# A change to a kernel

A Trainium2 kernel in Tile. Each change is traced through the code before it is run; then its result is given, and at the end why.

## The inputs

From the reference program:

~~~python
D_MODEL = 1024
BATCH = 1
SEQ = 512
DEPTH = 1
CHUNK = 64
N_MEM = 256
HEAD_DIM = 64
FOX_HEADS = 8
CHUNK_HEADS = 8
FOX_WIDTH = FOX_HEADS * HEAD_DIM
CHUNK_WIDTH = CHUNK_HEADS * HEAD_DIM
IN_COLS = 3 * FOX_WIDTH + FOX_HEADS + 3 * CHUNK_WIDTH
Q_BLOCK = 128
LEFT_CHUNKS = 8
REL_CLIP = 128
NUM_REL = CHUNK + REL_CLIP
MEM_HEADS = 4
MEM_HEAD_DIM = D_MODEL // MEM_HEADS
D_FF = -(-8 * D_MODEL // 768) * 256
EPS = 1e-6
NEG_INF = -1e30
N_MIXERS = 3
ATTN_GROUPS = ((128, 1), (512, 4), (2048, 16))
ATTN_N_GROUPS = len(ATTN_GROUPS)
ATTN_HEADS_PER_GROUP = 8
ATTN_HEAD_DIM = 64
ATTN_BLOCK = 128
ATTN_GROUP_WIDTH = ATTN_HEADS_PER_GROUP * ATTN_HEAD_DIM
ATTN_IN_WIDTH = ATTN_N_GROUPS * 3 * ATTN_GROUP_WIDTH
CONV_CHANNELS = D_MODEL
CONV_WIDTH = 31
HGRN_EXPAND = 128
HGRN_HEADS = D_MODEL // HGRN_EXPAND
HGRN_KEY_DIM = HGRN_HEADS * HGRN_EXPAND
HGRN_HEAD_V = D_MODEL // HGRN_HEADS
HGRN_VALUE_DIM = HGRN_HEADS * HGRN_HEAD_V
HGRN_CHUNK = 64
FFN_HIDDEN = 2816
def setup_inputs(seed=0):
    out = dict(first_inputs(seed))
    for name, value in second_inputs(seed + 1).items():
        if name != "x":
            out[name + "_2"] = value
    return out
def setup_inputs(seed=0):
    import zlib
    import numpy as np
    out = dict(_drawn_inputs(seed))
    spreads = {}
    factors = {'mixer_norm_2': 8.0,
     'ffn_norm_2': 6.859,
     'attn_q_gain_2': 8.0,
     'attn_k_gain_2': 8.0,
     'ffn_conv_b_2': 7.098}
    for name, (base, spread) in spreads.items():
        noise = np.random.default_rng([zlib.crc32(name.encode()), seed]).standard_normal(out[name].shape)
        drawn = base * np.exp(spread * noise) if base else spread * noise
        out[name] = __import__('jax').numpy.asarray(drawn.astype(out[name].dtype))
    for name, factor in factors.items():
        out[name] = (out[name] * factor).astype(out[name].dtype)
    return out
~~~

## The kernel

This version passes the check below. Parts that the changes do not touch are left out, as marked.

~~~python
from contextlib import ExitStack
import concourse.bass as bass
import concourse.tile as tile
from concourse import mybir
F32 = mybir.dt.float32
F32R = mybir.dt.float32r
AF = mybir.ActivationFunctionType
ALU = mybir.AluOpType
AX = mybir.AxisListType.X
PSUM = bass.MemoryType.PSUM
DRAM = bass.MemoryType.DRAM
S, D, FF, M = 512, 1024, 2816, 256
NT = S // 128
KD = D // 128
NFF = FF // 128
EPS = 1e-6
NEG = -1e30
BIG = 3.0e38
TABLES = "natural_log_exp_and_others"
C_ID, C_CAUS, C_TRI, C_BAND, C_RES, C_END = 0, 128, 256, 768, 1024, 1152
UNIT = 1056
RATE, RATE1 = 1.0, 1.0
SKEW = 1
RATE2, DELAY = 0.4, 12
ORDER = (1, 4, 4)
class Pair:
    def __init__(self, hi, lo):
        self.hi, self.lo = hi, lo
    def __getitem__(self, key):
        return Pair(self.hi[key], self.lo[key])
class Feeder:
    def __init__(self):
        self.work, self.due = [], 0.0
    def add(self, *generators):
        self.work.extend(generators)
    def step(self, rate=1.0):
        self.due += rate
        while self.due >= 1.0:
            self.due -= 1.0
            if not self.one():
                self.due = 0.0
    def one(self):
        while self.work:
            try:
                next(self.work[0])
                return True
            except StopIteration:
                self.work.pop(0)
        return False
    def drain(self, keep=0):
        while len(self.work) > keep:
            self.one()
class Ahead:
    def __init__(self, makers, ahead):
        self.makers, self.ahead, self.ready = list(makers), ahead, []
    def get(self):
        while self.makers and len(self.ready) <= self.ahead:
            self.ready.append(self.makers.pop(0)())
        return self.ready.pop(0)
class Kernel:
    def __init__(self, tc, args, out):
        self.tc, self.nc, self.a, self.out = tc, tc.nc, args, out
    def mm3(self, ps, lhs, rhs, first, last):
        mm = self.nc.tensor.matmul
        mm(ps, lhs.hi, rhs.hi, start=first, stop=False)
        mm(ps, lhs.hi, rhs.lo, start=False, stop=False)
        mm(ps, lhs.lo, rhs.hi, start=False, stop=last)
    def split(self, pair, src):
        self.nc.scalar.activation(pair.hi, src, AF.Copy)
        self.nc.vector.tensor_sub(pair.lo, src, pair.hi.bitcast(F32))
    def split_scaled(self, pair, src, scale):
        self.nc.scalar.activation(pair.hi, src, AF.Copy, scale=scale)
        self.nc.vector.scalar_tensor_tensor(
            pair.lo, src, scale, pair.hi.bitcast(F32), op0=ALU.mult, op1=ALU.subtract
        )
    def weights(self, parts, kt, n, pools=None):
        nc = self.nc
        raw = self.wraw.tile([128, UNIT], F32, tag="wr", name="wr")
        ph, pl = pools or (self.whi, self.wlo)
        hi = ph.tile([128, UNIT], F32R, tag="wh", name="wh")
        lo = pl.tile([128, UNIT], F32R, tag="wl", name="wl")
        view = lambda t: t[:, : kt * n].rearrange("p (k n) -> p k n", k=kt)
        for c, w, src in parts:
            nc.sync.dma_start(view(raw)[:, :, c : c + w], src)
        self.split(Pair(hi[:, : kt * n], lo[:, : kt * n]), raw[:, : kt * n])
        return Pair(view(hi), view(lo))
    def wcols(self, name, c0, n=128, k0=0, kt=KD, pools=None):
        src = self.a[name].rearrange("(k p) n -> p k n", p=128)[:, k0 : k0 + kt, c0 : c0 + n]
        return self.weights([(0, n, src)], kt, n, pools)
    def rstd(self, ss, n, k=1, more=None):
        nc = self.nc
        r = self.tiny.tile([128, 4 * k], F32, tag=f"r{k}", name="r")
        v, y0, t, y = (r[:, i * k : (i + 1) * k] for i in range(4))
        if more is None:
            nc.vector.tensor_scalar(v, ss, 1.0 / n, EPS, op0=ALU.mult, op1=ALU.add)
        else:
            nc.vector.tensor_scalar(v, ss, more, EPS, op0=ALU.add, op1=ALU.add)
        nc.scalar.activation(t, v, AF.Ln)
        nc.scalar.activation(y0, t, AF.Exp, scale=-0.5)
        nc.vector.tensor_mul(t, y0, y0)
        nc.vector.tensor_mul(t, t, v)
        nc.vector.tensor_scalar(t, t, -0.5, 1.5, op0=ALU.mult, op1=ALU.add)
        nc.vector.tensor_mul(y, y0, t)
        return y
    def square(self, x, ss, n=0):
        self.nc.scalar.activation(self.junk[n], x, AF.Square, scale=D**-0.5, accum_out=ss)
    def parts(self, name):
        return self.tiny.tile([128, NT, 2], F32, tag=name, name=name, bufs=2)
    def gain(self, name):
        g = self.gpool.tile([128, D], F32, tag="g", name="g")
        self.nc.gpsimd.dma_start(g, self.a[name].to_broadcast([128, D]))
        return g
    def turn(self, x, g, y, hT, t):
        nc = self.nc
        for q in range(2):
            xs = self.xpool.tile([128, 512], F32, tag="xs", name="xs")
            c = slice(512 * q, 512 * q + 512)
            nc.vector.scalar_tensor_tensor(xs, x[:, c], y, g[:, c], op0=ALU.mult, op1=ALU.mult)
            ps = self.bank("t", (128, 4, 128))
            for k in range(4):
                nc.tensor.transpose(ps[:, k, :], xs[:, k * 128 : k * 128 + 128], self.ident)
            self.split(hT[:, 4 * q : 4 * q + 4, t * 128 : (t + 1) * 128], ps)
    def pre(self, x, g, hT, t):
        ss = self.tiny.tile([128, 2], F32, tag="ss", name="ss")
        for c in range(2):
            self.square(x[:, c * 512 : (c + 1) * 512], ss[:, c : c + 1])
        self.turn(x, g, self.rstd(ss[:, 0:1], 1, more=ss[:, 1:2]), hT, t)
    def next_stage(self, hT, gn, res, ss):
        nc, sx = self.nc, ss if res is None else self.parts("sx")
        def add(t):
            y = self.rstd(ss[:, t, 0:1], 1, more=ss[:, t, 1:2])
            for c in range(2):
                h = slice(512 * c, 512 * c + 512)
                nc.vector.scalar_tensor_tensor(
                    self.x[:, t, h], self.gained(t)[:, h], y, res(t)[:, h], op0=ALU.mult, op1=ALU.add
                )
                self.square(self.x[:, t, h], sx[:, t, c : c + 1], 1)
        def turn(t):
            y = self.rstd(sx[:, t, 0:1], 1, more=sx[:, t, 1:2])
            self.turn(self.x[:, t, :], gn, y, hT, t)
        for t in range(NT + SKEW):
# ... lines 142 to 145 left out
    def bank(self, tag="mm", shape=(128, 512)):
        return self.psum[tag].tile(list(shape), F32, tag=tag, name=tag)
    def lin_t(self, w, hT, ps, n0=0, n1=S):
        for k in range(KD):
            self.mm3(ps[:, n0:n1], w[:, k, :], hT[:, k, n0:n1], k == 0, k == KD - 1)
    def out_proj(self, lhs, kt, name, row0, evac, last=8, pools=None, at=None, between=None, halves=(0, 1)):
        for c in halves:
            acc = [self.bank() for _ in range(NT)]
            units = list(range(0, kt, 2))
            tail = units[len(units) - last // 2 :] if c else []
            def block(t, k0, w):
                for k in range(k0, min(k0 + 2, kt)):
                    self.mm3(acc[t], lhs(k, t), w[:, k - k0, :], k == 0, k == kt - 1)
            for k0 in units[: len(units) - len(tail)]:
                if c == 0 and k0 == at:
                    between()
# ... lines 162 to 165 left out
            for t in range(NT):
                for k0, w in ws:
                    block(t, k0, w)
                evac(c, t, acc[t])
    def stack_q(self, q1, q2, ps, i, scale):
        nc = self.nc
        own, oth = (slice(0, 64), slice(64, 128))[:: 1 if i == 0 else -1]
        scale = scale if isinstance(scale, float) else scale[own]
        nc.scalar.activation(q1[own], ps[own], AF.Copy, scale=scale)
        nc.scalar.activation(q2[oth], ps[own], AF.Copy, scale=scale)
        nc.vector.scalar_tensor_tensor(
            q2[own], ps[own], scale, q1[own].bitcast(F32), op0=ALU.mult, op1=ALU.subtract
        )
        nc.gpsimd.tensor_scalar(
            q1[oth], q2[own].bitcast(F32), 1.0, 1.0, op0=ALU.mult, op1=ALU.mult
        )
    def stack_k(self, kk, ps, i, scale):
        nc = self.nc
        own, oth = (slice(0, 64), slice(64, 128))[:: 1 if i == 0 else -1]
        scale = scale if isinstance(scale, float) else scale[own]
        nc.scalar.activation(kk[own], ps[own], AF.Copy, scale=scale)
        nc.vector.scalar_tensor_tensor(
            kk[oth], ps[own], scale, kk[own].bitcast(F32), op0=ALU.mult, op1=ALU.subtract
        )
    def qk(self, dst, q1, q2, kk, c0, c1):
        self.nc.tensor.matmul(dst, q1, kk[:, c0:c1], start=True, stop=False)
        self.nc.tensor.matmul(dst, q2, kk[:, c0:c1], start=False, stop=True)
    def pv(self, dst, v, pt, first, last):
        self.nc.tensor.matmul(dst, v, pt.hi, start=first, stop=False)
        self.nc.tensor.matmul(dst, v, pt.lo, start=False, stop=last)
    def merge(self, pool, acc, o, i, r=1):
        nc = self.nc
        rows = slice(64 * i, 64 * i + 64)
        t = pool.tile([128, S], F32, tag="tmp", name="tmp")
        nc.scalar.activation(t[rows], acc[64:128], AF.Copy)
        out, a, b = o[rows], acc[0:64], t[rows]
        if r > 1:
            out = out.rearrange("p (m r) -> p r m", r=r)
            a, b = (x.rearrange("p (r m) -> p r m", r=r) for x in (a, b))
        nc.vector.tensor_add(out, a, b)
    def normed(self, kt=KD):
        return Pair(
            self.hpool.tile([128, kt, S], F32R, tag="hh", name="hh"),
            self.hpool.tile([128, kt, S], F32R, tag="hl", name="hl"),
        )
    def run(self, stop=99):
        with ExitStack() as ctx:
            tc, nc = self.tc, self.nc
            pool = lambda name, bufs, **kw: ctx.enter_context(
                tc.tile_pool(name=name, bufs=bufs, **kw)
            )
            self.const = pool("const", 1)
            self.tiny = pool("tiny", 8)
            self.wraw, self.whi, self.wlo = pool("wraw", 3), pool("whi", 4), pool("wlo", 4)
            self.hpool = pool("hpool", 1)
            self.dram = pool("dram", 1, space=DRAM)
            self.pstack = ExitStack()
            ctx.callback(lambda: self.pstack.close())
            self.c = self.const.tile([128, C_END], F32, name="c")
            nc.scalar.dma_start(self.c, self.a["consts"])
            self.junk = [
                self.const.tile([128, 512], mybir.dt.bfloat16, name=f"junk{n}") for n in range(2)
            ]
            self.ident = self.c[:, C_ID : C_ID + 128]
            self.ones = self.const.tile([128, 2], F32, name="ones")
            nc.vector.memset(self.ones, 1.0)
            nc.scalar.preload_act_table_set(TABLES)
            for n, stage in enumerate((self.mixer, self.memory, self.ffn1, self.dilated, self.ffn2)):
                if n < stop:
                    with ExitStack() as self.stage:
                        stage(ctx)
            if stop < 5 and stop != 1:
                for t in range(NT):
                    nc.sync.dma_start(self.out[t * 128 : (t + 1) * 128, :], self.x[:, t, :])
    def right(self, name, bufs, stack=None):
        return (stack or self.stage).enter_context(
            self.tc.tile_pool(name=name, bufs=bufs, side="right", reuse_waits="tile")
        )
    def use_banks(self, **banks):
        self.pstack.close()
        self.psum = {
            tag: self.pstack.enter_context(
                self.tc.tile_pool(name=f"ps_{tag}", bufs=n, space=PSUM, reuse_waits="tile")
            )
            for tag, n in banks.items()
        }
    def norms(self, stack, xs=2):
        self.gpool = stack.enter_context(self.tc.tile_pool(name="g", bufs=2, reuse_waits="tile"))
        self.xpool = stack.enter_context(self.tc.tile_pool(name="xs", bufs=xs, reuse_waits="tile"))
    def mixer(self, ctx):
        tc, nc, a, const = self.tc, self.nc, self.a, self.const
        hT = self.normed()
        self.use_banks(mm=3, o=1, s=2, t=2)
        gcol = const.tile([128, 8], F32, name="gcol")
        bf = const.tile([128, 8], F32, name="bf")
        lf = const.tile([128, NT, 8], F32, name="lf")
        rel_d = self.dram.tile([8, 128, 640], F32, name="rel_d")
        negc_d = self.dram.tile([8, S], F32, name="negc_d")
        keep = ExitStack()
        one = self.right("one", 1, keep)
        with ExitStack() as st:
            self.norms(st)
            g = self.gain("g_mix_pre")
            xs = []
            for t in range(NT):
                x = self.xpool.tile([128, D], F32, tag="x", name="x", bufs=4)
                nc.sync.dma_start(x, a["x"][t * 128 : (t + 1) * 128, :])
                xs.append(x)
            for t in range(NT):
                self.pre(xs[t], g, hT, t)
            nc.gpsimd.dma_start(gcol, a["g_out"])
            nc.gpsimd.dma_start(bf, a["b_fgate"].to_broadcast([128, 8]))
            ext = self.gpool.tile([8, 640], F32, name="ext")
            nc.gpsimd.dma_start(ext[:, 383:575], a["rel_rev"])
            nc.vector.tensor_copy(ext[:, 0:383], ext[:, 383:384].to_broadcast([8, 383]))
            nc.vector.tensor_copy(ext[:, 575:640], ext[:, 574:575].to_broadcast([8, 65]))
            nc.gpsimd.dma_start(rel_d, ext.unsqueeze(1).to_broadcast([8, 128, 640]))
        oT = Pair(one.tile([128, 8, S], F32R, name="oTh"), one.tile([128, 8, S], F32R, name="oTl"))
        rs = []
        with ExitStack() as st:
            vpool, qk, bp, pp, tp, op, sqp = (
# ... lines 287 to 289 left out
            w_in = a["w_in"].rearrange("(k p) n -> p k n", p=128)
            feed = Feeder()
            cols = ((0, 512, 1024), (1544, 2056, 2568))
            order = [("v", 0, 0), ("h", 0, 0), ("h", 0, 1), ("v", 0, 1), ("h", 0, 2), ("h", 0, 3),
# ... lines 294 to 310 left out
            ws = Ahead(makers, 2)
            vs = {}
            def values(kind, half):
                gate = kind == 0 and half == 0
                n = 264 if gate else 256
                w = [ws.get(), ws.get()]
                v = vs[kind, half] = vpool.tile([128, NT, 4, 128], F32R, tag="v", name="v")
                for t in range(NT):
                    ps = self.bank()
                    for k in range(KD):
                        self.mm3(
                            ps[:, :n], hT[:, k, t * 128 : (t + 1) * 128], w[k // 4][:, k % 4, :],
                            k == 0, k == KD - 1,
                        )
                        if k % 2:
                            yield
                    pv = ps[:, 0:256].rearrange("p (h d) -> p h d", h=4)
                    self.split(Pair(v[:, t, :, 0:64], v[:, t, :, 64:128]), pv)
                    if gate:
                        self.log_gate(lf[:, t, :], ps[:, 256:264], bf)
                if gate:
                    self.cumulate(lf, negc_d, op)
            stacks = {}
            def heads(kind, p):
                new = [
                    [qk.tile([128, S], F32R, tag=n, name=n) for n in ("q1", "q2", "kk")]
                    for _ in range(2)
                ]
                for side in range(2):
                    w, ps = ws.get(), self.bank()
                    for k in range(KD):
                        self.mm3(ps, w[:, k, :], hT[:, k, :], k == 0, k == KD - 1)
                        yield
                    for i in range(2):
                        if side == 0:
                            self.stack_q(*new[i][:2], ps, i, 0.125)
                        else:
                            self.stack_k(new[i][2], ps, i, 1.0)
                stacks[kind, p] = new
            def bias(kind, h):
                b = bp.tile([128, S], F32, tag="b", name="b")
                if kind == 0:
                    nc.gpsimd.dma_start(b, negc_d[h : h + 1, :].to_broadcast([128, S]))
                    bd = bp.tile([128, NT, 128], F32, tag="bd", name="bd")
                    mask = self.c[:, C_CAUS : C_CAUS + 128]
                    nc.gpsimd.tensor_add(
                        bd, b.rearrange("p (i n) -> p i n", i=NT),
                        mask.unsqueeze(1).to_broadcast([128, NT, 128]),
                    )
                    return b, bd
                nc.gpsimd.dma_start(
                    b,
                    bass.AP(
                        tensor=rel_d.tensor, offset=rel_d.offset + h * 128 * 640 + 127,
                        ap=[[639, 128], [1, S]],
                    ),
                )
                nc.gpsimd.memset(b[0:64, 448:512], NEG)
                return b, None
            def scores(kind, p, j, out):
                q1, q2, kk = stacks[kind, p][j]
                b, bd = biases.pop((kind, 2 * p + j))
                m = self.tiny.tile([128, 4 * NT], F32, tag="m", name="m")
                for i in range(NT):
# ... lines 375 to 377 left out
                    x = pp.tile([128, n], F32, tag=f"p{i}", name="p")
# ... lines 379 to 393 left out
            def turned(ps, half, tags):
                pt = Pair(*(
                    tp.tile([128, 2 + 2 * half, 256], F32R, tag=f"{n}{half}", name="pt")
                    for n in "hl"
                ))
                for i in (2 * half, 2 * half + 1):
                    tr = self.bank(tags[i % len(tags)], (128, 4, 128))
                    for j in range(i + 1):
                        nc.tensor.transpose(tr[:, j, :], ps[i][:, j * 128 : (j + 1) * 128], self.ident)
                    c = (i % 2) * 128
                    self.split(pt[:, : i + 1, c : c + 128], tr[:, : i + 1, :])
                    yield
                return pt
            def weighed(kind, p, j, acc, pt, half):
                v = vs[kind, p // 2][:, :, (2 * p + j) % 4, :]
                last = 2 * half + 1
                for i in range(last + 1):
                    c0 = 128 if i == last else 0
                    self.pv(
                        acc[:, half * 256 + c0 : half * 256 + 256], v[:, i, :],
                        pt[:, i, c0:256], i == 0, i == last,
                    )
            def outputs(kind, p, j, ps, o):
                acc = self.bank("o")
                for half in range(2):
                    pt = yield from turned(ps, half, "t")
                    weighed(kind, p, j, acc, pt, half)
                    if half == 0:
                        yield
                self.merge(op, acc, o, j)
                yield
            def finish(kind, p, o):
                if p == 0:
                    self.sq = sqp.tile([128, S], F32, tag="sq", name="sq")
                    nc.scalar.activation(self.sq, o, AF.Square)
                else:
                    s2 = op.tile([128, S], F32, tag="tmp", name="tmp")
                    nc.scalar.activation(s2, o, AF.Square)
                    nc.gpsimd.tensor_add(self.sq, self.sq, s2)
                n = 4 * kind + p
                self.split_scaled(oT[:, n, :], o, gcol[:, n : n + 1])
                if p == 3:
# ... lines 436 to 441 left out
                    r = const.tile([128, NT], F32, name=f"rs{kind}")
                    nc.vector.tensor_copy(r, ps[:, :NT])
                    nc.vector.tensor_copy(r, self.rstd(r, 512, NT))
                    rs.append(r)
            biases = {}
            def ask(kind, h):
                if kind < 2 and (kind, h) not in biases:
                    biases[kind, h] = bias(kind, h)
            def attention(kind, p):
# ... lines 451 to 453 left out
                o = op.tile([128, S], F32, tag="o", name="o")
# ... lines 455 to 457 left out
                    yield next(a)
                    yield next(b)
                yield from a
                yield from b
                yield from outputs(kind, p, 1, pr[1], o)
                finish(kind, p, o)
            kept = {}
            def scores_only(kind, p):
                kept[p] = [[], []]
                for j in range(2):
                    ask(kind, 2 * p + j)
                    yield from scores(kind, p, j, kept[p][j])
            def outputs_only(kind, ps):
                late = []
                for p in ps:
                    o = op.tile([128, S], F32, tag="o", name="o")
                    for j in range(2):
                        acc = self.bank("o" if j else "mm")
                        for half in range(2):
                            pt = yield from turned(kept[p][j], half, "ts")
                            late.append((p, j, acc, pt, half, o))
                            if len(late) > 1:
                                close(kind, *late.pop(0))
                close(kind, *late.pop(0))
            def close(kind, p, j, acc, pt, half, o):
                weighed(kind, p, j, acc, pt, half)
                if half:
                    self.merge(op, acc, o, j)
                    if j:
                        finish(kind, p, o)
            for what, kind, n in order:
                for _ in (heads if what == "h" else values)(kind, n):
                    feed.step(RATE)
                if what == "h":
                    feed.add((scores_only if kind and n > 1 else attention)(kind, n))
            feed.add(outputs_only(1, (2, 3)))
            first = self.hpool.tile([128, NT, D], F32, tag="hh", name="first")
            while len(rs) < 1:
                feed.one()
            for c in range(2):
                w = [self.wcols("w_out", c * 512, 512, k0, 2) for k0 in (0, 2)]
                for t in range(NT):
                    ps = self.bank()
                    for k in range(4):
                        self.mm3(
                            ps, oT[:, k, t * 128 : (t + 1) * 128], w[k // 2][:, k % 2, :], k == 0, k == 3
                        )
                        feed.step(RATE1)
                    nc.scalar.activation(
                        first[:, t, c * 512 : (c + 1) * 512], ps, AF.Copy, scale=rs[0][:, t : t + 1]
                    )
            feed.drain()
        self.use_banks(mm=4, s=2, t=2)
        self.x = ctx.enter_context(tc.tile_pool(name="x", bufs=1, reuse_waits="tile")).tile([128, NT, D], F32, name="x")
        self.ypool = ctx.enter_context(tc.tile_pool(name="y", bufs=1, reuse_waits="tile"))
        self.link = ExitStack()
        self.norms(self.link)
        xin = self.link.enter_context(tc.tile_pool(name="xin", bufs=1, reuse_waits="tile"))
        self.x0 = xs = {}
        for t in reversed(range(NT)):
            xs[t] = xin.tile([128, D], F32, tag=f"x{t}", name="x")
            nc.gpsimd.dma_start(xs[t], a["x"][t * 128 : (t + 1) * 128, :])
        mem = self.hpool.tile([128, 2, D], F32, tag="hl", name="mem")
        nc.gpsimd.dma_start(mem, a["mem"].rearrange("(t p) d -> p t d", p=128))
        gm, gp = self.gain("g_mem_kv"), self.gain("g_mix_post")
        mT = self.ypool.tile([128, 2, KD, M], F32R, tag="y", name="mT")
        self.mT = mT = Pair(mT[:, 0], mT[:, 1])
        self.sy = self.parts("sy")
        for t in range(2):
            self.pre(mem[:, t, :], gm, mT, t)
        for c in range(2):
            h = slice(c * 512, (c + 1) * 512)
            w = [self.wcols("w_out", c * 512, 512, k0, 2) for k0 in (4, 6)]
            for t in range(NT):
# ... lines 532 to 537 left out
                nc.vector.scalar_tensor_tensor(
                    y, ps, rs[1][:, t : t + 1], first[:, t, h], op0=ALU.mult, op1=ALU.add
                )
                self.square(y, self.sy[:, t, c : c + 1])
                nc.vector.tensor_mul(y, y, gp[:, h])
        keep.close()
    def log_gate(self, lf, z, b):
        nc = self.nc
        t = self.tiny.tile([128, 16], F32, tag="lg", name="lg")
        u, e = t[:, 0:8], t[:, 8:16]
        nc.vector.tensor_add(u, z, b)
        nc.vector.scalar_tensor_tensor(e, u, -1.0, u, op0=ALU.mult, op1=ALU.min)
        nc.scalar.activation(e, e, AF.Exp)
        nc.scalar.activation(e, e, AF.Ln, bias=self.ones[:, 0:1])
        nc.vector.scalar_tensor_tensor(lf, u, 0.0, e, op0=ALU.min, op1=ALU.subtract)
    def cumulate(self, lf, dst, pool):
        nc = self.nc
        ps = self.bank()
        for t in range(NT):
            nc.tensor.matmul(
                ps[:8, t * 128 :], lf[:, t, :], self.c[:, C_TRI : C_TRI + S - t * 128],
                start=t == 0, stop=t == NT - 1,
            )
        c = pool.tile([8, S], F32, tag="tmp", name="negc")
        nc.scalar.activation(c, ps[:8, :], AF.Copy, scale=-1.0)
        nc.gpsimd.dma_start(dst, c)
    def memory(self, ctx):
        nc, mT = self.nc, self.mT
        qp = self.right("q", 1)
        tile_of = lambda c: Pair(
            qp.tile([128, S], F32R, tag=f"h{c}", name="qh"), qp.tile([128, S], F32R, tag=f"l{c}", name="ql")
        )
        qm = []
        with ExitStack() as st:
            both = lambda pool, shape: Pair(
                pool.tile(shape, F32R, name="h"), pool.tile(shape, F32R, name="l")
            )
            km = both(self.right("km", 1, st), [128, KD, M])
            for c in range(KD):
                w = self.wcols("w_mem_kv", c * 128)
                ps = self.bank()
                self.lin_t(w, mT, ps, 0, M)
                self.split(km[:, c, :], ps[:, :M])
            self.hT = hT = self.normed()
            gq = self.gain("g_mem_pre")
# ... lines 583 to 587 left out
            for c in range(2):
# ... lines 589 to 597 left out
                for t in range(2):
                    self.split(vm[:, t, c * 512 : (c + 1) * 512], acc[t])
            oT = []
            def queries(h):
                for c in (2 * h, 2 * h + 1):
                    w = self.wcols("w_mem_q", c * 128)
                    ps = self.bank()
                    self.lin_t(w, hT, ps)
                    qm.append(tile_of(c))
                    self.split_scaled(qm[c], ps, 1.0 / 16)
            def scores(h):
                res = []
                for half in range(2):
# ... lines 611 to 618 left out
                    m = self.tiny.tile([128, 8], F32, tag="mm", name="mm")
                    nc.vector.reduce_max(m[:, 0:2], s, axis=AX)
                    nc.vector.tensor_scalar(m[:, 2:4], m[:, 0:2], -1.0, None, op0=ALU.mult)
                    p = pp.tile([128, 2, M], F32, tag="p", name="p")
# ... lines 623 to 635 left out
            def outputs(h, ps):
                acc = [self.bank("s" if h == 3 else "mm") for _ in range(2)]
                for half in range(2):
                    tr = self.bank("t", (128, 2, 2, 128))
# ... lines 640 to 644 left out
                    pt = Pair(
                        tp.tile([128, 2, 256], F32R, tag="h", name="mth"),
                        tp.tile([128, 2, 256], F32R, tag="l", name="mtl"),
                    )
                    self.split(
                        Pair(pt.hi.rearrange("p j n -> p (j n)"), pt.lo.rearrange("p j n -> p (j n)")),
                        tr.rearrange("p j i n -> p (j i n)"),
                    )
# ... lines 653 to 658 left out
                for n, c in enumerate((2 * h, 2 * h + 1)):
                    oT.append(tile_of(c))
                    self.split(oT[c], acc[n])
            ps = {}
            queries(0)
# ... lines 664 to 668 left out
            self.gpool = self.stage.enter_context(
                self.tc.tile_pool(name="g1", bufs=1, reuse_waits="tile")
            )
            gp = self.gain("g_mem_post")
            y = self.ypool.tile([128, NT, D], F32, tag="y", name="y")
            ss = self.parts("sy")
            def evac(c, t, acc):
                h = slice(c * 512, (c + 1) * 512)
                self.square(acc, ss[:, t, c : c + 1])
                nc.vector.tensor_mul(y[:, t, h], acc, gp[:, h])
            lhs = lambda k, t: oT[k][:, t * 128 : (t + 1) * 128]
# ... lines 680 to 688 left out
        self.gained = lambda t: y[:, t, :]
        self.next_stage(self.hT, gn, lambda t: self.x[:, t, :], ss)
    def ffn(self, up, down, hidden, evac, pool, bufs, head=4):
        hT = self.hT
        ahp, alp = self.right("ah", bufs), self.right("al", bufs)
        wt = self.right("th", 3), self.right("tl", 3)
        split = (0, 7, 14, NFF)
        for part in range(3):
            f0, f1 = split[part : part + 2]
            acts = {}
            todo = [(f, side) for f in range(f0, f1) for side in range(2)]
            ps = {}
            def act(f):
                a = hidden(f, ps.pop((f, 0)), ps.pop((f, 1)))
                acts[f] = Pair(
                    ahp.tile([128, S], F32R, tag="a", name="ah"),
                    alp.tile([128, S], F32R, tag="a", name="al"),
                )
                self.split(acts[f], a)
            n = head if part == 0 else 0
            if n:
# ... lines 710 to 726 left out
    def ffn1(self, ctx):
        nc = self.nc
        pool = self.right("f", 2)
        def hidden(f, g, u):
            s = pool.tile([128, S], F32, tag="s", name="s")
            self.last = nc.scalar.activation(s, g, AF.Silu)
            nc.vector.tensor_mul(s, s, u)
            return s
        y = self.ypool.tile([128, NT, D], F32, tag="y", name="y")
        ss = self.parts("sy")
        self.norms(self.stage)
        gp, gn = self.gain("g_ffn_post"), self.gain("mixer_norm_2")
        def evac(part, c, t, ps):
            h = slice(c * 512, (c + 1) * 512)
            dst = y[:, t, h]
            if part == 0:
                nc.scalar.activation(dst, ps, AF.Copy)
            else:
                nc.vector.tensor_add(dst, ps, dst)
            if part == 2:
                self.square(dst, ss[:, t, c : c + 1])
                nc.vector.tensor_mul(dst, dst, gp[:, h])
        self.ffn("w_gate_up", "w_down", hidden, evac, pool, 9)
        with self.tc.issue_after(self.last.ins):
            nc.scalar.preload_act_table_set(TABLES)
        self.hT = self.normed()
        self.gained = lambda t: y[:, t, :]
        self.next_stage(self.hT, gn, lambda t: self.x[:, t, :], ss)
    def dilated(self, ctx):
        nc, hT, const = self.nc, self.hT, self.const
        gq = const.tile([128, 6], F32, name="gq")
        nc.gpsimd.dma_start(gq, self.a["qk_gain"])
        nc.vector.tensor_scalar(gq[:, 0:3], gq[:, 0:3], 0.125, None, op0=ALU.mult)
        pp = self.right("dp", 8)
        self.use_banks(mm=2, x=2, s=2, t=1, o=1)
        o01 = self.ypool.tile([128, 2, 4, S], F32, tag="y", name="o01")
        w_in = self.a["attn_w_in_2"].rearrange("(k p) n -> p k n", p=128)
        with ExitStack() as st:
# ... lines 765 to 768 left out
            hotf = op.tile([8, 4, 128], F32, tag="tmp", name="hotf")
            nc.gpsimd.dma_start(hotf, self.a["onehot"])
            hot = op.tile([8, 4, 128], F32R, tag="hot", name="hot", bufs=1)
            nc.vector.tensor_copy(hot, hotf)
            o2 = lp.tile([128, 4, S], F32, name="o2", bufs=1)
            stats = [self.tiny.tile([128, 2, 8, NT], F32, name=f"st{g}", bufs=1) for g in range(3)]
            feed = Feeder()
            order = [("v", 0, 2), ("h", 0, 0), ("h", 0, 1), ("h", 0, 2), ("h", 0, 3),
                     ("v", 1, 0), ("h", 1, 0), ("h", 1, 1), ("v", 1, 1), ("h", 1, 2), ("h", 1, 3),
# ... lines 778 to 791 left out
            def tokens(k, b, r):
                if r == 1:
                    return hT[:, k, b * 128 : (b + 1) * 128]
                f = lambda x: x[:, k, :].rearrange("p (m r) -> p r m", r=r)[:, b, :]
                return Pair(f(hT.hi), f(hT.lo))
            def values(g, n):
                halves = (0, 1) if n == 2 else (n,)
                w = {h: [ws.get(), ws.get()] for h in halves}
                for h in halves:
                    vs[g, h] = vpool.tile([128, NT, 4, 128], F32R, tag="v", name="v")
                for b in range(NT):
                    for h in halves:
                        ps = self.bank()
                        for k in range(KD):
                            self.mm3(
                                ps[:, :256], tokens(k, b, ORDER[g]), w[h][k // 4][:, k % 4, :],
                                k == 0, k == KD - 1,
                            )
                            yield
                        pv = ps[:, 0:256].rearrange("p (h d) -> p h d", h=4)
                        v = vs[g, h]
                        self.split(Pair(v[:, b, :, 0:64], v[:, b, :, 64:128]), pv)
            stacks = {}
            def heads(g, p):
                w = [ws.get(), ws.get()]
                turned = [self.bank("x"), self.bank("x")]
                new = stacks[g, p] = [
                    [qk.tile([128, S], F32R, tag=n, name=n) for n in ("q1", "q2", "kk")]
                    for _ in range(2)
                ]
                def turn(half, n):
                    for b in range(2):
                        for i, dst in enumerate(turned):
                            c = (2 * half + b) * 128
                            nc.tensor.transpose(
                                dst[:, c : c + 128],
                                n[:, b * 256 + i * 128 : b * 256 + i * 128 + 128], self.ident,
                            )
                    if half:
                        for i in range(2):
                            self.stack_q(*new[i][:2], turned[0], i, gq[:, g : g + 1])
                            self.stack_k(new[i][2], turned[1], i, gq[:, 3 + g : 4 + g])
                        feed.add((scores_only if (g, p) in LAST else attention)(g, p))
                for half in range(2):
                    ps = self.bank("mm", (128, 2, 256))
                    for b in range(2):
                        for k in range(KD):
                            self.mm3(
                                ps[:, b, :], tokens(k, 2 * half + b, ORDER[g]),
                                w[k // 4][:, k % 4, :], k == 0, k == KD - 1,
                            )
                            yield
                    n = npool.tile([128, 8, 64], F32, tag="n", name="n")
                    pv = ps.rearrange("p b (h d) -> p (b h) d", d=64)
                    nc.scalar.activation(n, pv, AF.Square)
                    ss = self.tiny.tile([128, 8], F32, tag="ss8", name="ss8")
                    nc.vector.reduce_sum(ss, n, axis=AX)
                    r = self.rstd(ss, 64, 8)
                    nc.vector.tensor_mul(n, pv, r.unsqueeze(2).to_broadcast([128, 8, 64]))
                    nf = n.rearrange("p h d -> p (h d)")
                    later.append([DELAY, lambda half=half, nf=nf: turn(half, nf)])
            LAST = ((2, 2), (2, 3))
            blk = lambda x, b: x[:, b * 128 : (b + 1) * 128]
            def scores(g, p, j, ps):
                q1, q2, kk = stacks[g, p][j]
                h = 2 * p + j
                at = lambda n, b: stats[g][:, n, h, b : b + 1]
                for half in range(2):
                    if g == 0 or half == 0:
                        s = self.bank("s", (128, 2, 256) if g == 0 else (128, 4, 128))
                        x = pp.tile([128, 2, 256] if g == 0 else [128, 4, 128], F32, tag="p", name="p")
                    for b in (2 * half, 2 * half + 1):
                        if g == 0:
                            c0 = 128 if b == 0 else 0
                            sb, xb = s[:, b % 2, c0:], x[:, b % 2, c0:]
                            mask = self.c[:, C_BAND + c0 : C_BAND + 256]
# ... lines 868 to 879 left out
                    if half:
                        r = self.tiny.tile([128, NT], F32, tag="rl", name="rl")
# ... lines 882 to 887 left out
            def parts(g):
                if g == 0:
                    return ((0, 0), (0, 1), (1, 1)), ((2, 2), (2, 3), (1, 2), (3, 3))
                return (tuple((b, b) for b in range(NT)),)
            def turned_p(g, ps, part):
                tr = self.bank("t", (128, 4, 128))
                n = len(part)
                for i, (j, b) in enumerate(part):
                    c = (j - b + 1) * 128 - (128 if b == 0 else 0) if g == 0 else 0
                    nc.tensor.transpose(tr[:, i, :], ps[b][:, c : c + 128], self.ident)
                pt = Pair(
                    tp.tile([128, 4, 128], F32R, tag="h", name="pth"),
                    tp.tile([128, 4, 128], F32R, tag="l", name="ptl"),
                )
                self.split(pt[:, :n, :], tr[:, :n, :])
                return pt
            def weighed(g, p, j, acc, pt, part):
                h = (2 * p + j) % 4
                i = 0
                while i < len(part):
                    k, b = part[i]
                    n = 2 if g == 0 and i == 0 else 1
                    f = lambda x: x[:, i : i + n, :].rearrange("p j n -> p (j n)")
                    first = i == 0 or g > 0
                    self.pv(
                        acc[:, b * 128 : (b + n) * 128], vs[g, p // 2][:, k, h, :],
                        Pair(f(pt.hi), f(pt.lo)), first, g > 0 or i + n == len(part),
                    )
                    i += n
            def out_of(g, p):
                return o01[:, g, p, :] if g < 2 else o2[:, p, :]
            def outputs(g, p, j, ps):
                acc = self.bank("o")
                for part in parts(g):
                    pt = turned_p(g, ps, part)
                    yield
                    weighed(g, p, j, acc, pt, part)
                    yield
                self.merge(op, acc, out_of(g, p), j, ORDER[g])
            def attention(g, p):
                pr = [[], []]
                yield from scores(g, p, 0, pr[0])
                a, b = scores(g, p, 1, pr[1]), outputs(g, p, 0, pr[0])
                for _ in range(2):
                    yield next(a)
                    yield next(b)
                yield from a
                yield from b
                yield from outputs(g, p, 1, pr[1])
            kept = {}
            def scores_only(g, p):
                kept[p] = [[], []]
                for j in range(2):
                    yield from scores(g, p, j, kept[p][j])
            def log_sums(g):
                x = self.tiny.tile([128, 8, NT], F32, name=f"lse{g}", bufs=1)
                nc.scalar.activation(x, stats[g][:, 1], AF.Ln)
                nc.vector.tensor_sub(x, x, stats[g][:, 0])
                return x
            def reorder(x):
# ... lines 948 to 950 left out
                y = lp.tile([8, S], F32, tag="wh", name="lT")
# ... lines 952 to 958 left out
                z = self.tiny.tile([128, 8, NT], F32, name="lse0r", bufs=1)
# ... lines 960 to 963 left out
            def spread(x):
                tr = self.bank("t", (128, 4, 128))
                for b in range(NT):
                    nc.tensor.transpose(tr[:8, b, :], x[:, :, b], self.ident)
                w = Pair(
                    lp.tile([8, S], F32R, tag="wh", name="wh"), lp.tile([8, S], F32R, tag="wl", name="wl")
                )
                view = lambda y: y.rearrange("p (m r) -> p r m", r=4)
                self.split(Pair(view(w.hi), view(w.lo)), tr[:8])
                return w
            def combine(g, w, p):
                wb = self.bank()
                nc.tensor.matmul(wb, hot[:, p, :], w.hi, start=True, stop=False)
                nc.tensor.matmul(wb, hot[:, p, :], w.lo, start=False, stop=True)
                o = out_of(g, p)
                nc.vector.tensor_mul(o, o, wb)
                if g == 1:
                    nc.gpsimd.tensor_add(o01[:, 0, p, :], o01[:, 0, p, :], o)
                if g == 2:
                    oT[p] = Pair(*(pp.tile([128, S], F32R, tag="p", name="oT") for _ in range(2)))
                    nc.vector.tensor_add(o, o, o01[:, 0, p, :])
                    self.split(oT[p], o)
            oT, ls = {}, {}
            for what, g, n in order:
                for _ in (heads if what == "h" else values)(g, n):
                    feed.step(RATE2)
                    for x in list(later):
                        x[0] -= 1
# ... lines 992 to 998 left out
                if what == "h" and (g, n) == (2, 3):
                    for _, f in later:
                        f()
                    later.clear()
            feed.drain()
            ls[2] = log_sums(2)
            m = self.tiny.tile([128, 8, NT], F32, name="lmax", bufs=1)
# ... lines 1006 to 1017 left out
            def close(p, j, acc, pt):
                weighed(2, p, j, acc, pt, parts(2)[0])
                self.merge(op, acc, out_of(2, p), j, ORDER[2])
            steps = [lambda g=g, p=p: combine(g, w[g], p) for g in range(2) for p in range(4)]
            for p in (2, 3):
                for j in range(2):
                    acc = self.bank("o" if j else "s")
                    late.append((p, j, acc, turned_p(2, kept[p][j], parts(2)[0])))
                    if len(late) > 1:
                        close(*late.pop(0))
                    if len(w) < 2:
                        w.append(spread(ls[len(w)]))
                    else:
                        for _ in range(4):
# ... lines 1032 to 1034 left out
            for p in range(4):
                combine(2, w[2], p)
        self.use_banks(mm=4, s=2, t=2)
        self.norms(self.stage)
        gn = self.gain("ffn_norm_2")
        ss = self.parts("sy")
        def evac(c, t, ps):
            x = self.x[:, t, c * 512 : (c + 1) * 512]
            nc.vector.tensor_add(x, ps, x)
            self.square(x, ss[:, t, c : c + 1])
        self.out_proj(
            lambda k, t: oT[k][:, t * 128 : (t + 1) * 128], 4, "attn_w_out_2", 0, evac, 4,
            (self.right("th", 2), self.right("tl", 2)),
        )
        self.hT = self.normed()
        self.next_stage(self.hT, gn, None, ss)
    def ffn2(self, ctx):
        nc = self.nc
        pool = self.right("f", 2)
        cw = self.const.tile([128, 2 * NFF, 4], F32, name="cw")
        nc.gpsimd.dma_start(cw, self.a["conv"])
        def conv(n, ps, tag):
            u = pool.tile([128, S], F32, tag=tag, name=tag)
            w0, w1, w2, b = (cw[:, n, j : j + 1] for j in range(4))
            nc.scalar.activation(u, ps, AF.Identity, bias=b, scale=w2)
            for d, w in ((1, w1), (2, w0)):
                nc.vector.scalar_tensor_tensor(
                    u[:, d:], ps[:, : S - d], w, u[:, d:], op0=ALU.mult, op1=ALU.add
                )
            return u
        def hidden(f, g, u):
            g, u = conv(f, g, "g"), conv(NFF + f, u, "u")
            nc.scalar.activation(g, g, AF.Silu)
            nc.vector.tensor_mul(g, g, u)
            return g
        def evac(part, c, t, ps):
            x = self.x[:, t, c * 512 : (c + 1) * 512]
            nc.vector.tensor_add(x, ps, x)
            if part == 2:
                nc.sync.dma_start(
                    self.out[t * 128 : (t + 1) * 128, c * 512 : (c + 1) * 512], x
                )
        self.ffn("ffn_w_up_2", "ffn_w_down_2", hidden, evac, pool, 9)
def _constants(np):
    i, j = np.arange(128)[:, None], np.arange(128)[None, :]
# ... lines 1080 to 1091 left out
    return (
        np.concatenate([np.asarray(p, np.float32) for p in parts], axis=1),
        np.ascontiguousarray(hot, np.float32),
    )
def _arrays(inputs):
# ... lines 1097 to 1115 left out
    gains = np.concatenate([x["attn_q_gain_2"][0], x["attn_k_gain_2"][0]])
    a["qk_gain"] = np.concatenate([gains, gains], axis=1).T
    a["conv"] = np.concatenate([x["ffn_conv_w_2"][0], x["ffn_conv_b_2"]]).reshape(
        4, 2 * NFF, 128
    ).transpose(2, 1, 0)
    return {n: np.ascontiguousarray(v) for n, v in a.items()}
def kernel(**inputs):
# ... lines 1123 to 1126 left out
    for n, v in _arrays(inputs).items():
        arrays[f"in_{n}_dram"] = v
        args[n] = nc.dram_tensor(
            f"in_{n}_dram", v.shape, mybir.dt.from_np(v.dtype), kind="ExternalInput"
        ).ap()
    out = nc.dram_tensor("out_0_dram", (S, D), F32, kind="ExternalOutput").ap()
    with tile.TileContext(nc, schedule_with_timeline_sim=True) as tc:
        Kernel(tc, args, out).run()
    r = run_bass_kernel_spmd(nc, [arrays], core_ids=[0])
    return r.results[0]["out_0_dram"].reshape(1, S, D)
~~~

## The check

Each version is built for the chip and then run in the instruction-level simulator with its race detector on. The run must end, and the outputs must be finite and agree with the reference within bounds. A version can fail by a data race, a semaphore race, a deadlock, NaN or inf, wrong values, a read of memory that it has not written, or a refusal by the build. The simulator fills memory that was never written with NaN and refuses most reads of bytes that still belong to an earlier tile. Tile gives a tile its slot at its first write; tiles of one tag take their slots in the order in which the code first writes them, while other ready work may be reordered; a deadlock over slots is found when the kernel is built.

## Change 1, to the kernel above

~~~diff
--- before.py
+++ after.py
@@ -216,7 +216,7 @@
             )
             self.const = pool("const", 1)
             self.tiny = pool("tiny", 8)
-            self.wraw, self.whi, self.wlo = pool("wraw", 3), pool("whi", 4), pool("wlo", 4)
+            self.wraw, self.whi, self.wlo = pool("wraw", 3), pool("whi", 3), pool("wlo", 3)
             self.hpool = pool("hpool", 1)
             self.dram = pool("dram", 1, space=DRAM)
             self.pstack = ExitStack()
@@ -472,7 +472,7 @@
                 for p in ps:
                     o = op.tile([128, S], F32, tag="o", name="o")
                     for j in range(2):
-                        acc = self.bank("o" if j else "mm")
+                        acc = self.bank("o")
                         for half in range(2):
                             pt = yield from turned(kept[p][j], half, "ts")
                             late.append((p, j, acc, pt, half, o))
@@ -492,8 +492,7 @@
                     feed.add((scores_only if kind and n > 1 else attention)(kind, n))
             feed.add(outputs_only(1, (2, 3)))
             first = self.hpool.tile([128, NT, D], F32, tag="hh", name="first")
-            while len(rs) < 1:
-                feed.one()
+            feed.drain()
             for c in range(2):
                 w = [self.wcols("w_out", c * 512, 512, k0, 2) for k0 in (0, 2)]
                 for t in range(NT):
@@ -502,11 +501,9 @@
                         self.mm3(
                             ps, oT[:, k, t * 128 : (t + 1) * 128], w[k // 2][:, k % 2, :], k == 0, k == 3
                         )
-                        feed.step(RATE1)
                     nc.scalar.activation(
                         first[:, t, c * 512 : (c + 1) * 512], ps, AF.Copy, scale=rs[0][:, t : t + 1]
                     )
-            feed.drain()
         self.use_banks(mm=4, s=2, t=2)
         self.x = ctx.enter_context(tc.tile_pool(name="x", bufs=1, reuse_waits="tile")).tile([128, NT, D], F32, name="x")
         self.ypool = ctx.enter_context(tc.tile_pool(name="y", bufs=1, reuse_waits="tile"))
~~~

### Trace

1. Hunks, in order.
- `pool("whi", 3), pool("wlo", 3)`: tags `wh` and `wl` go from four slots to three. `wraw` stays at 3.
- `acc = self.bank("o")` in the mixer's `outputs_only`: j = 0 moves from tag `mm` (3 banks) to tag `o` (1 bank).
- `feed.drain()` replaces `while len(rs) < 1: feed.one()`.
- `feed.step(RATE1)` and the later `feed.drain()` are removed.

2. Space: two slots of 1056 x 4 = 4224 bytes per partition are given back, and nothing grows. The bank total stays mm=3, o=1, s=2, t=2, which is 8.

3. Does one `o` bank suffice for `outputs_only`? Trips:
- (j0, half 0) is queued.
- (j0, half 1) is queued, so `close` runs j0 half 0, the first write of acc0.
- (j1, half 0) is queued, so `close` runs j0 half 1 and then `self.merge(op, acc, o, j)`, the last read of acc0.
- (j1, half 1) is queued, so `close` runs j1 half 0, the first write of acc1.
A tile takes its slot at first write, so acc1 takes the bank after acc0's merge. The next p repeats this, and the final `close` handles the last entry. The single bank serves them in turn.

4. Does the early drain leave anything unwritten? `rs.append(r)` runs in `finish` at p == 3 for each kind. After the full drain both entries exist, so `rs[0]` and later `rs[1]` are set. `first` takes tag `hh` from hT.hi at its first activation; hT's readers (`heads`, `values`) are all emitted earlier. The removed steps only paced generators that are now empty. Part of `finish` and `scores` is left out, but their order relative to each other is unchanged.

5. Three `wh` slots in the mixer: `Ahead(makers, 2)` makes A, B, C on the first get and D on the second, so `values` has four tiles requested. Does D block? D is a prefetch: the matmuls of this `values` call read `w[k // 4]`, only A and B. D's split waits for A's last matmul while other ready work proceeds. After A is released, D gets its slot. This costs overlap only.

6. Three slots in `out_proj`: `tail` can hold `last // 2` = 4 units at c == 1. `dilated` passes its own pools with last = 4, so it holds 2 in 2 slots. Memory's call is left out; with four `mm` banks the partial products of all t could start before the fourth unit, so nothing is settled there.

7. Three slots in dilated's `values`. The first order entry is `("v", 0, 2)`, and n == 2 gives `halves = (0, 1)`, with `w = {h: [ws.get(), ws.get()] for h in halves}`: four weight tiles W0, W1 (h = 0) and W2, W3 (h = 1). The loop is `for b in range(NT): for h in halves`, so W0 is last read at b = 3, h = 0, and W3 is first read at b = 0, h = 1, k = 4. All four are truly live together, unlike step 5. The makers are in lines left out; `dilated`'s printed lines show no other weight pool, and `weights` defaults to `pools or (self.whi, self.wlo)`.

8. Could reordering run all h = 0 work first and free W0? Banks are `mm=2`, and `self.bank()` tiles are first written in code order.
- b0h0 takes bank 0, finishes and is evacuated.
- b0h1 takes bank 1, accumulates k = 0..3 with W2, then waits for W3.
- b1h0 takes bank 0, finishes and is evacuated.
- b1h1 takes bank 0, does k = 0..3, then waits for W3.
- b2h0 finds both banks held.
W3 needs a slot, and W0 is released only after b3h0, which comes behind b2h0. The three `wh` slots hold W0, W1 and W2. W1 is also read through b3h0, and W2 through b3h1. The feeder is empty at this first entry, so nothing else gives back an `mm` bank. The cycle is closed.

9. Could a tile from an earlier stage hold or ease this? Earlier tiles can only hold slots, never add a fourth. With four slots the same loop fits exactly.

10. Weighing: the bank move and the early drain close in steps 3 and 4. The slot cut meets four simultaneously live weight tiles in `dilated`, on every schedule, if its makers use the default pools as the printed code suggests. The forecast is a slot deadlock found at the build.

Verdict before the run: it deadlocks (chance of passing: 10 in 100).

### Result

The version deadlocked.

~~~text
DeadlockException: Deadlock detected!
Tile wh_7507 (needed by I-7510, InstActivation from kernel.py::69) is waiting for a slot of tag 'wh' (without tag= or offset=, a tile's tag is its name) of pool 'whi' (bufs=3); all of that tag's slots are held by wh_7489, wh_7495, wh_7501.
Tile wr_7744 (needed by I-7747, InstDMACopy from kernel.py::84) is waiting for a slot of tag 'wr' (without tag= or offset=, a tile's tag is its name) of pool 'wraw' (bufs=3); all of that tag's slots are held by wr_7506, wr_7512, wr_7519.
Tile mm_7636 (needed by I-7637, InstMatmult from kernel.py::65) is waiting for a slot of tag 'mm' (without tag= or offset=, a tile's tag is its name) of pool 'ps_mm' (bufs=2); all of that tag's slots are held by mm_7555, mm_7609.
If the tiles on a line above must be live at the same time, raise bufs= for their tag or give some of them another tag.
  line 1130, in kernel: with tile.TileContext(nc, schedule_with_timeline_sim=True) as tc:
~~~

## Trying a fix

Steps 7 and 8 found this. `wh_7489`, `wh_7495`, `wh_7501` are W0 to W2 and `wh_7507` is W3. `mm_7555` and `mm_7609` are b0h1 and b1h1, and `mm_7636` is b2h0. Making h the outer loop needs two weight tiles live and keeps the cut.

~~~diff
--- before.py
+++ after.py
@@ -794,18 +794,16 @@
             def values(g, n):
                 halves = (0, 1) if n == 2 else (n,)
-                w = {h: [ws.get(), ws.get()] for h in halves}
                 for h in halves:
-                    vs[g, h] = vpool.tile([128, NT, 4, 128], F32R, tag="v", name="v")
-                for b in range(NT):
-                    for h in halves:
+                    w = [ws.get(), ws.get()]
+                    v = vs[g, h] = vpool.tile([128, NT, 4, 128], F32R, tag="v", name="v")
+                    for b in range(NT):
                         ps = self.bank()
                         for k in range(KD):
                             self.mm3(
-                                ps[:, :256], tokens(k, b, ORDER[g]), w[h][k // 4][:, k % 4, :],
+                                ps[:, :256], tokens(k, b, ORDER[g]), w[k // 4][:, k % 4, :],
                                 k == 0, k == KD - 1,
                             )
                             yield
                         pv = ps[:, 0:256].rearrange("p (h d) -> p h d", h=4)
-                        v = vs[g, h]
                         self.split(Pair(v[:, b, :, 0:64], v[:, b, :, 64:128]), pv)
             stacks = {}
~~~

W0 and W1 are now released after the four blocks of h = 0, before W3 is needed, and the order of `ws.get()` stays. Each h keeps its arithmetic and yields, and no space is added. Tag order means the earlier `wh` tiles were already served. The remaining risk is in the left-out makers, later weight users that the first deadlock hid, and a race in the mixer's early drain. These weigh little. Chance of passing: 87 in 100.

The patched version passed the check.

The run confirms that three `wh` and `wl` slots suffice with h as the outer loop, and that the bank move and early drain pass in this combination; none of these was tested alone, and the patched version was not run on a chip. The patch cures the fault and keeps the whole change. It gives up the alternation of the two halves within each b. The mixer's `values` already takes one half per call and needs no mending.

## Why change 1 failed

The deciding rule comes from the message: tiles that must be live at the same time need that many slots of their tag. Before the change, `pool("whi", 4), pool("wlo", 4)` protected the loop in `dilated`: its four weight tiles fitted exactly, so the two `mm` banks could never stay filled with accumulations waiting for a weight whose slot only a later block frees.

On a chip. The build stops while the instructions are being ordered, so no program exists and nothing reaches a chip.

The trace in hindsight. The forecast was right, and steps 7 and 8 decided it. Step 8 holds bank by bank: b1h1 takes bank 0 once b1h0 is evacuated, while b0h1 keeps bank 1. The spacing of the `mm` numbers supports this: one accumulation takes 27 of them (a tile, 24 matmuls and two instructions of `split`), and the three named tiles lie 54 and 27 apart. Step 7 rested on left-out makers, now supported by pool 'whi' in the message. Its clause that `dilated`'s printed lines show no other weight pool is false as worded: they show `self.right("th", 2), self.right("tl", 2)`, but only for the later `out_proj`, so its count stands. The doubt of step 6 about memory's `out_proj` is settled for the check, since the patched version passed; the call is left out, so whether it uses the default pools is not shown. The same run bears out steps 3 and 4 on the bank move and the early drain.

To carry over. When a weight pool loses a slot, count for each loop how many of its tiles are first read before the last read of the first one, and check whether the accumulator banks let the releasing reads run first.
